# A change to a kernel

A Trainium2 kernel in Tile. Each change is traced through the code before it is run; then its result is given, and at the end why.

## The inputs

From the reference program:

~~~python
D_MODEL = 1024
BATCH = 1
SEQ = 1024
DEPTH = 1
RET_HEADS = 4
RET_DK = 128
RET_DV = 128
RET_CHUNK = 128
RET_FWD_DECAY_OFFSET = 5.0
RET_BWD_DECAY_OFFSET = 5.5
RET_THETA_BASE = 10000.0
DIFF_HEADS = 4
DIFF_DH = 64
DIFF_DV = 2 * DIFF_DH
Q_BLOCK = 128
N_BUCKETS = 32
MAX_DISTANCE = 128
N_EXPERTS = 16
EXPERT_FF = 1024
CAPACITY_FACTOR = 2
NORM_EPS = 1e-6
RET_QK_W = RET_HEADS * RET_DK
RET_V_W = RET_HEADS * RET_DV
DIFF_QK_W = DIFF_HEADS * DIFF_DH
DIFF_V_W = DIFF_HEADS * DIFF_DV
N_BRANCHES = 2
IN_SIZES = (RET_QK_W, RET_QK_W, RET_V_W, RET_V_W,
            DIFF_QK_W, DIFF_QK_W, DIFF_QK_W, DIFF_QK_W, DIFF_V_W,
            D_MODEL, D_MODEL)
IN_COLS = sum(IN_SIZES)
kernel_name = 'hybrid_retention_diffattn_ec_moe'
_drawn_inputs = setup_inputs
def setup_inputs(seed: int = 0) -> dict:
    key = jax.random.key(seed)
    ks = jax.random.split(key, 24)
    f32 = jnp.float32
    nrm = lambda k, shape, s: jax.random.normal(k, shape, f32) * s
    gain = lambda k, shape: 1.0 + 0.02 * jax.random.normal(k, shape, f32)
    L, D = DEPTH, D_MODEL
    return {
        'x': nrm(ks[0], (BATCH, SEQ, D), 1.0),
        'c': nrm(ks[1], (BATCH, D), 1.0),
        'w_ada': nrm(ks[2], (L, D, 6 * D), D ** -0.5),
        'b_ada': nrm(ks[3], (L, 6 * D), 0.01),
        'norm_mix_g': gain(ks[4], (L, D)),
        'w_in': nrm(ks[5], (L, D, IN_COLS), D ** -0.5),
        'ret_gn_g': gain(ks[6], (L, RET_V_W)),
        'diff_subln_g': gain(ks[7], (L, DIFF_DV)),
        'lambda_q1': nrm(ks[8], (L, DIFF_DH), 0.1),
        'lambda_k1': nrm(ks[9], (L, DIFF_DH), 0.1),
        'lambda_q2': nrm(ks[10], (L, DIFF_DH), 0.1),
        'lambda_k2': nrm(ks[11], (L, DIFF_DH), 0.1),
        'w_ret_out': nrm(ks[12], (L, RET_V_W, D), RET_V_W ** -0.5),
        'w_diff_out': nrm(ks[13], (L, DIFF_V_W, D), DIFF_V_W ** -0.5),
        'w_o': nrm(ks[14], (L, D, D), D ** -0.5),
        'rel_bias': nrm(ks[15], (N_BUCKETS, DIFF_HEADS), 0.5),
        'norm_ffn_g': gain(ks[16], (L, D)),
        'w_router': nrm(ks[17], (L, D, N_EXPERTS), D ** -0.5),
        'w_exp_gate': nrm(ks[18], (L, N_EXPERTS, D, EXPERT_FF), D ** -0.5),
        'w_exp_up': nrm(ks[19], (L, N_EXPERTS, D, EXPERT_FF), D ** -0.5),
        'w_exp_down': nrm(ks[20], (L, N_EXPERTS, EXPERT_FF, D), EXPERT_FF ** -0.5),
        'final_g': gain(ks[21], (D,)),
    }
def setup_inputs(seed=0):
    import zlib
    import numpy as np
    out = dict(_drawn_inputs(seed))
    spreads = {}
    factors = {'b_ada': 3.06,
     'norm_mix_g': 3.633,
     'ret_gn_g': 4.72,
     'diff_subln_g': 6.559,
     'lambda_q1': 3.116,
     'lambda_k1': 8.0,
     'lambda_q2': 8.0,
     'norm_ffn_g': 3.662,
     'final_g': 2.749}
    for name, (base, spread) in spreads.items():
        noise = np.random.default_rng([zlib.crc32(name.encode()), seed]).standard_normal(out[name].shape)
        drawn = base * np.exp(spread * noise) if base else spread * noise
        out[name] = __import__('jax').numpy.asarray(drawn.astype(out[name].dtype))
    for name, factor in factors.items():
        out[name] = (out[name] * factor).astype(out[name].dtype)
    return out
~~~

## The kernel

This version passes the check below. Parts that the changes do not touch are left out, as marked.

~~~python
import math
from contextlib import ExitStack
import numpy as np
import concourse.bass as bass
import concourse.tile as tile
from concourse import mybir
from concourse._compat import with_exitstack
F32 = mybir.dt.float32
F32R = mybir.dt.float32r
BF = mybir.dt.bfloat16
I32 = mybir.dt.int32
I16 = mybir.dt.int16
AF = mybir.ActivationFunctionType
OP = mybir.AluOpType
AX = mybir.AxisListType
PSUM = bass.MemoryType.PSUM
# ... lines 17 to 26 left out
C_TRI, C_IOTA, C_PIDX, C_KDF, C_KDB, C_QDF, C_QDB, C_G, C_N = (
# ... lines 28 to 34 left out
def shape_constants():
    i = np.arange(128, dtype=_f)
    t = np.zeros((128, C_N), _f)
    t[:, C_TRI:C_TRI + 128] = i[:, None] < i[None, :]
# ... lines 39 to 62 left out
def lay_out(w):
# ... lines 64 to 81 left out
    def col(v, n=8):
        return np.asarray(v).reshape(n, 128).T
# ... lines 84 to 97 left out
def encoder_block(ctx: ExitStack, tc: tile.TileContext, a, out, lim=99, tap=None):
    nc = tc.nc
    V, A, G, T, SY = nc.vector, nc.scalar, nc.gpsimd, nc.tensor, nc.sync
# ... lines 101 to 103 left out
    def mm(o, l, r, start, stop):
        T.matmul(o, l, r, start=start, stop=stop)
    def mm3(o, lh, ll, rh, rl, start, stop):
        mm(o, lh, rh, start, False)
        mm(o, lh, rl, False, False)
        mm(o, ll, rh, False, stop)
    def split(hi, lo, src, eng=V):
        A.activation(hi, src, AF.Copy)
# ... lines 112 to 114 left out
    def rsqrt(pool, v, n, tg):
        i = pool.tile([128, n], I32, name=tg + "_i")
        V.tensor_scalar(i[:], v.bitcast(I32), 1, None, op0=OP.logical_shift_right)
        m = pool.tile([128, n], F32, name=tg + "_m")
# ... lines 119 to 121 left out
        t = pool.tile([128, n], F32, name=tg + "_t")
        y = pool.tile([128, n], F32, name=tg + "_y", bufs=2)
# ... lines 124 to 132 left out
    def rms(pool, q, tg, n=1, meanwhile=None):
        v = pool.tile([128, n], F32, name=tg + "_v", bufs=3)
        V.tensor_scalar(v[:], q, 1.0 / D, EPS, op0=OP.mult, op1=OP.add)
        y = pool.tile([128, n], F32, name=tg + "_y", bufs=3)
        A.activation(y[:], v[:], AF.Sqrt)
        m = pool.tile([128, n], F32, name=tg + "_m", bufs=3)
# ... lines 139 to 148 left out
    def defer(n, f):
        later.append((clock[0] + n, f))
# ... lines 151 to 159 left out
    cp = ctx.enter_context(tc.tile_pool(name="cp", bufs=1))
# ... lines 161 to 164 left out
    for half in range(2):
        src += [a["w_out"][j] for j in range(8)]
        for tg in range(2):
# ... lines 168 to 179 left out
    class Weights:
# ... lines 181 to 186 left out
        def ring(self, pool, tag, n=1, once=0):
            self.rings.append((pool, tag, n, [], once))
        def load(self, most=99):
            while self.loads < len(src) and most:
                for pool, tag, n, q, once in self.rings:
                    if len(q) < n:
                        break
                    if q[0] < self.splits and not once:
                        q.pop(0)
# ... lines 196 to 198 left out
                q.append(self.loads)
# ... lines 200 to 204 left out
        def split_to(self, n, eng=None):
            eng = eng or self.eng
            while self.splits < min(n, self.loads, self.end):
# ... lines 208 to 210 left out
                split(h[:], l[:], self.raw.pop(i)[:], self.other(i) or eng)
# ... lines 212 to 219 left out
        def take(self, n=1, ahead=True):
            self.held = self.taken
            self.split_to(self.held + (HL if ahead else n))
            r = [self.hl.pop(self.taken + i) for i in range(n)]
            self.taken += n
            return r
    W = Weights()
    W.end = len(src)
    W.ring(ws, "raw", 2)
    evctx = ctx.enter_context(ExitStack())
    evp = evctx.enter_context(tc.tile_pool(name="evp", bufs=2))
    RIGHT = "right"
    sctx = ctx.enter_context(ExitStack())
    sp = sctx.enter_context(tc.tile_pool(name="sp", bufs=1, side=RIGHT))
# ... lines 234 to 248 left out
    ident = idt[:]
    tab = cp.tile([128, C_N], F32, name="tab")
    aff = cp.tile([128, 8, 16], F32, name="aff")
# ... lines 252 to 268 left out
    pp = pctx.enter_context(tc.tile_pool(name="pp", bufs=2, space=PSUM))
# ... lines 270 to 285 left out
    def x_root(t, n=2):
        for u in range(n):
            junk = sp.tile([128, 1024], BF, name="junk", bufs=2)
            A.activation(junk[:], xt(t + u), AF.Square, accum_out=ssq[:, t + u:t + u + 1])
        r = rms(sp, ssq[:, t:t + n], "xr%d" % n, n)
        for u in range(n):
            dg[t + u] = sp.tile([128, 128], F32, name="dg", bufs=4)
            V.tensor_scalar(dg[t + u][:], ident, r[:, u:u + 1], None, op0=OP.mult)
    def x_turn(t):
        p = pp.tile([128, 8, 128], F32, name="big")
        for k in range(8):
            mm(p[:, k, :], xt(t)[:, k * 128:(k + 1) * 128], dg[t][:], True, True)
        return p
    def x_keep(t, p):
# ... lines 300 to 302 left out
        else:
            A.activation(o, p[:], AF.Copy)
    wac = {}
    def seeds(j):
        wac[j] = [sp.tile([128, 2, 128], F32, name="ac", bufs=4) for u in range(2)]
        for k in range(2):
            A.activation(wac[j][k][:], wa[j][:, k], AF.Copy, scale=sc[:, k:k + 1])
# ... lines 310 to 317 left out
    def mod_cols(j):
        p = pp.tile([128, 512], F32, name="t")
        for m in range(2):
            mm(p[:, m:m + 1], wac[j][0][:, m, :], ones[:, 0:1], True, True)
# ... lines 322 to 324 left out
        for u in range(2):
            s = slice(u * 512, u * 512 + 512)
            A.activation(xT[:, j, s], xT[:, j, s], AF.Identity, scale=A1[:, j:j + 1], bias=B1[:, j:j + 1])
            A.activation(hH[:, j, s], xT[:, j, s], AF.Copy)
# ... lines 329 to 335 left out
    W.load()
    load_wa(1)
    W.ring(sp, "xt", once=4)
    W.load()
# ... lines 340 to 343 left out
    for t in range(NT):
# ... lines 345 to 351 left out
        if t >= 6:
            W.split_to(t - 5, G)
# ... lines 354 to 365 left out
    pa[0] = [pp.tile([128, 512], F32, name="mm")[:] for u in range(2)]
    for i in range(1, 3):
        p = pp.tile([128, 2, 512], F32, name="big")
# ... lines 369 to 382 left out
    W.split_to(3)
    first = W.take(3, ahead=False)
# ... lines 385 to 391 left out
    for j in range(8):
        main(j, 0 if j else 2)
        if j + 2 < 8:
# ... lines 395 to 402 left out
            elif j < 5:
                wq.append(load_w(*order[j - 1]))
            if j == 1:
                W.split_to(4)
# ... lines 407 to 414 left out
        if j == 4:
            p = pp.tile([128, 512], F32, name="t")
            mm(p[0:4, :], rb[:], oh[:], True, True)
            uo = sp.tile([4, 512], F32, name="xt", bufs=4)
            A.activation(uo[:], p[0:4, :], AF.Copy)
            SY.dma_start(us[:], uo[:])
        if j == 6:
            tri = cp.tile([128, 128], BF, name="tri")
            G.tensor_copy(tri[:], tab[:, C_TRI:C_TRI + 128])
            for u in range(2):
                V.scalar_tensor_tensor(lj[:], lt[:, 2 * u], 1.0, lt[:, 2 * u + 1], op0=OP.mult, op1=OP.mult,
                                       accum_out=ls[:, u:u + 1])
            A.activation(ls[:], ls[:], AF.Exp)
# ... lines 428 to 433 left out
    def finish():
        while done:
            done.pop(0)()
    def proj_T(evac):
        (hi, lo), = W.take(ahead=False)
        for half in range(2):
            s = slice(half * 512, half * 512 + 512)
            p = pp.tile([128, 512], F32, name="mm")
            for g in range(4):
                if g == 1 or half == 0 and g == 3:
                    W.split_to(min(W.held + 3, W.splits + 1))
# ... lines 445 to 449 left out
                if g == 3:
                    done.append(lambda p=p, half=half: evac(p, half))
                yield
    def proj_N(evac):
        hl2 = W.take(2, ahead=False)
        for t2 in range(4):
            p = pp.tile([128, 2, 256], F32, name="mm")
            for u in range(2):
                s = slice((t2 * 2 + u) * 128, (t2 * 2 + u) * 128 + 128)
                for g in range(2):
                    if u == 0 and g == 0:
                        finish()
                    if t2 < 2 and u == 1 and g == 0:
                        W.split_to(W.held + 3 + t2)
# ... lines 464 to 467 left out
                    if u and g:
                        done.append(lambda p=p, t2=t2: evac(p, t2))
                    yield
    def evac_qk(i):
        f = 0.125 if i < 4 else 1.0
        dst = qs if i < 4 else ks
        def go(p, half):
            oh_ = evp.tile([128, 512], F32R, name="ev0")
            ol_ = evp.tile([128, 512], F32R, name="ev1")
            A.activation(oh_[:], p[:], AF.Copy, scale=f)
            V.scalar_tensor_tensor(ol_[:], p[:], f, r32(oh_[:]), op0=OP.mult, op1=OP.subtract)
            s = slice(half * 512, half * 512 + 512)
# ... lines 480 to 495 left out
    tiles = {}
    def evac_r(n, c):
        def go(p, t2):
            o = evp.tile([128, 2, 256], F32, name="ev0")
            if n in "vg":
                A.activation(o[:], p[:], AF.Copy)
            else:
                f = KSCALE if n == "k" else 1.0
                t1 = evp.tile([128, 2, 2, 2, 64], F32, name="ev1")
                for u in range(2):
                    t = t2 * 2 + u
                    px = p[:, u, :].rearrange("p (h d) -> p h d", h=4)
                    cb = tiles["cst"][:, t, None, 0:64].to_broadcast([128, 4, 64])
                    sb = tiles["cst"][:, t, None, 64:128].to_broadcast([128, 4, 64])
# ... lines 510 to 520 left out
    def gen_d():
        W.lazy = 3
        for i in range(3):
            o = xT[:, 2 * i:2 * i + 2, :].bitcast(F32R)
            for half in range(2):
                c = slice(half * 512, half * 512 + 512)
                A.activation(o[:, 0, c], pa[i][half], AF.Copy, scale=0.125)
                V.scalar_tensor_tensor(o[:, 1, c], pa[i][half], 0.125, r32(o[:, 0, c]), op0=OP.mult, op1=OP.subtract)
# ... lines 529 to 535 left out
    def gen_mod():
        SY.dma_start(bs[:], bass.AP(tensor=us.tensor, offset=us.offset, ap=[[512, 4], [0, 128], [1, 511]]))
        for m in range(4):
            ac = pp.tile([128, 1024], F32, name="big")
# ... lines 540 to 542 left out
            for k2 in range(4):
                w = wq.pop(0)
# ... lines 545 to 552 left out
                if n < 16:
                    wq.append(load_w(*order[n]))
                yield
            yield
            for u in range(2):
                p = pp.tile([128, 512], F32, name="t")
                mm(p[0:1, :], ones[:, 0:1], al[:, u * 512:(u + 1) * 512], True, True)
# ... lines 560 to 562 left out
    def weave(main, sides):
        sides = list(sides)
        i = j = 0
        for _ in main:
            i += 1
            tick()
            while sides:
                g, ns, nm = sides[0]
                if j * nm >= i * ns:
# ... lines 572 to 574 left out
                if next(g, g) is g:
                    sides.pop(0)
                    i = j = 0
        for g, ns, nm in sides:
            for _ in g:
# ... lines 580 to 582 left out
    def gen_attn():
        nonlocal ap_
        sctx.close()
        ap_ = actx.enter_context(tc.tile_pool(name="ap", bufs=1, side=RIGHT))
# ... lines 587 to 591 left out
        def load_h(h):
# ... lines 593 to 595 left out
            G.tensor_copy(strip[:, 0:768], far[:, 0, h:h + 1].to_broadcast([128, 768]))
            G.tensor_copy(strip[:, 1152:1920], far[:, 1, h:h + 1].to_broadcast([128, 768]))
            kk = []
            for s in range(2):
# ... lines 600 to 602 left out
                kk.append(kt)
# ... lines 604 to 610 left out
        def load_q(h, q2):
            qq = []
            for l in range(2):
# ... lines 614 to 617 left out
                qq.append(q)
# ... lines 619 to 625 left out
        def scores(i):
# ... lines 627 to 631 left out
            for s in range(2):
                p = pp.tile([128, 1024], F32, name="big")
                for f in range(2):
                    for l in range(2):
                        mm(p[:, f * 512:(f + 1) * 512], qq[l][:, s, b * 128:(b + 1) * 128],
                           kk[s][:, f * 512:(f + 1) * 512], l == 0, l == 1)
                ps.append(p)
            return ps
        def soft(i, s, p):
# ... lines 641 to 645 left out
            V.tensor_tensor_reduce(e[:], p[:], strip[:, 896 - 128 * qb:1920 - 128 * qb], scale=1.0,
                                   scalar=-3.0e38, op0=OP.add, op1=OP.max, accum_out=m[:])
            V.tensor_scalar(m[:], m[:], -1.0, None, op0=OP.mult)
            return e, m
        def expo(em):
            e, m = em
            z = ap_.tile([128, 1], F32, name="z", bufs=4)
            A.activation(e[:], e[:], AF.Exp, bias=m[:], accum_out=z[:])
            return e, z
        def combine(pr):
            rr = []
            for s, (e, z) in enumerate(pr):
                r = ap_.tile([128, 1], F32, name="r", bufs=4)
                V.reciprocal(r[:], z[:])
                rr.append(r)
            V.tensor_tensor(rr[1][:], rr[1][:], nlam[:], op=OP.mult)
            (e0, _), (e1, _) = pr
            A.activation(e0[:], e0[:], AF.Copy, scale=rr[0][:])
            V.scalar_tensor_tensor(e0[:], e1[:], rr[1][:], e0[:], op0=OP.mult, op1=OP.add)
            return e0
        at = {}
        def turn(i, e0, u):
# ... lines 668 to 671 left out
            p = pp.tile([128, 4, 128], F32, name="t")
            for k in range(4):
                T.transpose(p[:, k, :], e0[:, (u * 4 + k) * 128:(u * 4 + k + 1) * 128], ident)
            o = slice(b * 128, b * 128 + 128)
            split(at[h, q2][u][0][:, :, o], at[h, q2][u][1][:, :, o], p[:])
        def pv(i):
            h, q2, _ = i
            vh, vl = hd[h][2:4]
            p = pp.tile([128, 512], F32, name="t")
# ... lines 681 to 684 left out
            A.activation(y[:], p[:, 0:256], AF.Copy)
            defer(2, lambda: SY.dma_start(yds[h, :, q2 * 256:(q2 + 1) * 256], y[:]))
        its = [(h, q2, b) for h in range(4) for q2 in range(4) for b in range(2)]
# ... lines 688 to 720 left out
    def gen_ret():
        nonlocal rp
        actx.close()
        rp = rctx.enter_context(tc.tile_pool(name="rp", bufs=1, side=RIGHT))
# ... lines 725 to 739 left out
        for u in range(8):
            y = yq.pop(0)
            if u + 2 - 1 < 8:
                yq.append(load_y(u + 2 - 1))
            A.activation(y[:], y[:], AF.Square)
            yield
            p = pp.tile([128, 512], F32, name="t")
            mm(p[0:1, :], ones[:, 0:1], y[:], True, True)
            sr = rp.tile([1, 512], F32, name="lg", bufs=2)
            A.activation(sr[:], p[0:1, :], AF.Copy)
# ... lines 750 to 761 left out
        def norm_load(u):
            y = load_y(u)
            z = rp.tile([128, 512], F32, name="lg", bufs=2)
            SY.dma_start(z[:], bass.AP(tensor=ssd.tensor, offset=ssd.offset + 4096 + u * 512, ap=[[0, 128], [1, 512]]))
            nl[u] = y, z
        def norm_apply(u):
            y, z = nl.pop(u)
# ... lines 769 to 793 left out
        def decayed(o):
            vd = rp.tile([128, 4, 2, 128], F32, name="vd")
            v3 = o["v"][:].rearrange("p (h e) -> p h e", h=4)
            for f, cc in ((0, C_KDF), (1, C_KDB)):
                G.tensor_tensor(vd[:, :, f, :], v3, tab[:, cc:cc + 4, None].to_broadcast([128, 4, 128]), op=OP.mult)
# ... lines 799 to 816 left out
        side = norm_all()
        for n in range(7, -1, -1):
# ... lines 819 to 821 left out
            p = pp.tile([128, 4, 2, 128], F32, name="big")
# ... lines 823 to 825 left out
            next(side, None)
            yield
            A.activation(st[n][:, :, 0, :], p[:, :, 0, :], AF.Copy)
# ... lines 829 to 834 left out
            next(side, None)
# ... lines 836 to 839 left out
        for _ in side:
            yield
        def last(n, y):
            p = pp.tile([128, 4, 128], F32, name="t")
            for h in range(4):
                T.transpose(p[:, h, :], y[:, h, :], ident)
            yo = rp.tile([128, 512], F32, name="yo")
            A.activation(yo[:], p[:].rearrange("p h e -> p (h e)"), AF.Copy)
            defer(2, lambda: SY.dma_start(yrs[:, :, n * 128:(n + 1) * 128].rearrange("h e c -> e h c"),
                                         yo[:].rearrange("p (h e) -> p h e", h=4)))
        def turned(o):
            th, tl = {}, {}
            for x in "kq":
                p = pp.tile([128, 4, 128], F32, name="t")
                for h in range(4):
                    T.transpose(p[:, h, :], o[x][:, h * 128:(h + 1) * 128], ident)
                th[x] = rp.tile([128, 4, 128], F32R, name="th" + x)
                tl[x] = rp.tile([128, 4, 128], F32R, name="tl" + x)
                split(th[x][:], tl[x][:], p[:])
            return th, tl
        prev = None
        tt = turned(nxt)
        for n in range(8):
# ... lines 863 to 874 left out
            p = pp.tile([128, 4, 128], F32, name="t")
# ... lines 876 to 888 left out
            pc = pp.tile([128, 4, 2, 128], F32, name="big")
# ... lines 890 to 897 left out
            pi = pp.tile([128, 4, 128], F32, name="t")
# ... lines 899 to 902 left out
            A.activation(y[:], pi[:], AF.Copy)
# ... lines 904 to 911 left out
            if n < 7:
                tt = turned(nxt)
# ... lines 914 to 932 left out
    def evac_g(i):
        def go(p, half):
            o = evp.tile([128, 512], F32, name="ev0")
            A.activation(o[:], p[:], AF.Sigmoid)
            defer(2, lambda: SY.dma_start(gts[i, :, half * 512:half * 512 + 512], o[:]))
# ... lines 938 to 941 left out
    def load_br(half):
        s = slice(half * 512, half * 512 + 512)
        raws = {}
        def load(nm, sr):
            for u in range(2):
                raw = op1.tile([128, 8, 128], F32, name="ml%d" % (u + 2) if half == 0 and nm == "d" else "yraw%d" % u)
                raws[nm, u] = raw[:].rearrange("p a b -> p (a b)").rearrange("p (a b) -> p a b", a=2)
                SY.dma_start(raws[nm, u], sr[u * 2:u * 2 + 2, :, s].rearrange("h e c -> e h c"))
        def parts(nm):
            hh = [op1.tile([128, 2, 512], F32R, name="yh%s%d" % (nm, u)) for u in range(2)]
            ll = [op1.tile([128, 2, 512], F32R, name="yl%s%d" % (nm, u)) for u in range(2)]
            for u in range(2):
                split(hh[u][:], ll[u][:], raws.pop((nm, u)))
                yield
            br[nm] = (hh, ll)
        load("r", yrs)
        if half == 0:
            load("d", ydn)
        for u in range(2 if half else 6):
            yield
        yield from parts("r")
        if half:
# ... lines 964 to 968 left out
    def load_gates(half, j):
        g = op1.tile([128, 1024], F32, name="gt%d" % (j % 2))[:].rearrange("p (b c) -> p b c", b=2)
        for u in range(2):
            SY.dma_start(g[:, u], gts[u * 8 + j, :, half * 512:half * 512 + 512])
        gq[half, j] = g
    br = {}
    octx = ctx.enter_context(ExitStack())
    def gen_br():
        nonlocal op1
        rctx.close()
        op1 = octx.enter_context(tc.tile_pool(name="op1", bufs=1, side=RIGHT))
# ... lines 980 to 982 left out
    def gen_main():
        W.eng = G
# ... lines 985 to 987 left out
        W.eng = V
    weave(gen_main(), [(gen_mod(), 25, 82), (gen_attn(), 107, 117), (gen_ret(), 126, 116), (gen_br(), 10, 8)])
    W.lazy = 0
# ... lines 991 to 1003 left out
    W.ahead()
    e1 = ctx.enter_context(tc.tile_pool(name="e1", bufs=1))
    pp = ctx.enter_context(tc.tile_pool(name="pq", bufs=1, space=PSUM))
    ep = ctx.enter_context(tc.tile_pool(name="ep", bufs=1, side=RIGHT))
    o2ctx = ctx.enter_context(ExitStack())
    op2 = o2ctx.enter_context(tc.tile_pool(name="op2", bufs=1, side=RIGHT))
    B2 = ep.tile([128, 1024], F32, name="ga2")
# ... lines 1011 to 1013 left out
    sq2 = op2.tile([128, 3], F32, name="sq2")
    wr2 = op2.tile([128, 8, 16], F32, name="wr2")
    rb2 = op2.tile([128, 16], F32, name="rb2")
    c2 = op2.tile([128, 2, 8], F32, name="c2")
    wrt = None
    def rows_in():
        nonlocal wrt
        SY.dma_start(ga1[:], bcast_rows(modrow[0:1, :]))
        SY.dma_start(B2[:], bcast_rows(modrow[1:2, :]))
        for u in range(2):
            SY.dma_start(c2[:, u], modrow[1 + u].rearrange("(k p) -> p k", p=128))
        SY.dma_start(A2[:], bcast_rows(modrow[2:3, :]))
        gf = op2.tile([128, 1024], F32, name="xr", bufs=2)
        SY.dma_start(gf[:], bcast_rows(a["rows"][4:5, :]))
        wrt = op2.tile([128, 8, 16], F32, name="xr", bufs=2)
        SY.dma_start(wrt[:].rearrange("p k e -> p (k e)"), a["w_router"])
        return gf
    def router_in():
        V.scalar_tensor_tensor(c2[:, 1], c2[:, 1], 1.0, cols[:, 33:41], op0=OP.add, op1=OP.mult)
        V.tensor_scalar(wrt[:], wrt[:], -1.0, None, op0=OP.mult)
        V.tensor_tensor(wr2[:], wrt[:], c2[:, 1, :, None].to_broadcast([128, 8, 16]), op=OP.mult)
        bT = ep.tile([128, 8, 128], F32, name="xg")
        A.activation(bT[:], c2[:, 0, :, None].to_broadcast([128, 8, 128]), AF.Copy)
        yield
        p = pp.tile([128, 512], F32, name="t", bufs=2)
        for k in range(8):
            mm(p[:, 0:16], bT[:, k, :], wrt[:, k, :], k == 0, k == 7)
        V.tensor_copy(rb2[:], p[:, 0:16])
    xq = {}
    ends = []
    def load_xr(t):
# ... lines 1045 to 1050 stand in the diff
        xr = xq.pop(t)
        x1 = ep.tile([128, 1024], F32, name="xh%d" % (t % 2))
        parts = [slice(0, 512), slice(512, 1024)] if final else [slice(0, 1024)]
        for i, c in enumerate(parts):
# ... lines 1055 to 1080 stand in the diff
            G.tensor_tensor(h2[:], x1[:], A2[:], op=OP.mult)
        yield 1
        if not quick:
            V.tensor_scalar(sq, sq, 1.0 / D, EPS, op0=OP.mult, op1=OP.add)
            r = rsqrt(op2, sq, 1, "hr%d" % (t % 2))[:]
        p = pp.tile([128, 512], F32, name="t", bufs=2)
        for k in range(8):
            mm(p[:, 0:16], x1T[:, k, :], wr2[:, k, :], k == 0, k == 7)
        if quick:
            ends.append((h2, p))
            return
        yield 1
        lg = op2.tile([128, 16], F32, name="lg", bufs=3)
        V.scalar_tensor_tensor(lg[:], p[:, 0:16], r, rb2[:], op0=OP.mult, op1=OP.add)
        mx = op2.tile([128, 1], F32, name="mx", bufs=2)
        V.tensor_reduce(mx[:], lg[:], axis=AX.X, op=OP.min)
        z = op2.tile([128, 1], F32, name="z", bufs=2)
        ex = op2.tile([128, 16], F32, name="ex", bufs=2)
        A.activation(ex[:], lg[:], AF.Exp, scale=-1.0, bias=mx[:], accum_out=z[:])
        h2 = ep.tile([128, 1024], F32, name="xl%d" % (t % 2))
        V.scalar_tensor_tensor(h2[:], x1[:], r, A2[:], op0=OP.mult, op1=OP.mult)
        V.reciprocal(z[:], z[:])
        V.tensor_scalar(aff[:, t, :], ex[:], z[:], None, op0=OP.mult)
        G.tensor_tensor(h2[:], h2[:], B2[:], op=OP.add)
        if t % 2:
            tails.append([join(t - 1), 1])
        if t == 4:
            tails.append([hold(), 0])
        yield 2
        SY.dma_start(h2s[rows, :], h2[:])
    def rsqrt_at(w, y):
        v, i, m, t = (w[:, k:k + 2] for k in range(0, 8, 2))
        V.tensor_scalar(i.bitcast(I32), v.bitcast(I32), 1, None, op0=OP.logical_shift_right)
        V.tensor_scalar(m, v, -0.5, None, op0=OP.mult)
        V.tensor_scalar(y[:].bitcast(I32), i.bitcast(I32), -1.0, float(0x5F3759DF), op0=OP.mult, op1=OP.add)
        for s in range(3):
            V.tensor_tensor(t, m, y[:], op=OP.mult)
# ... lines 1118 to 1154 stand in the diff
        V.tensor_scalar(below, tab[:, C_IOTA:C_IOTA + 128], tab[:, C_PIDX:C_PIDX + 1], None, op0=OP.is_lt)
        V.memset(cnt[:], 0.0)
        pay = ep.tile([128, 8, 2, 5], BF, name="pay2")
        G.tensor_copy(pay[:, :, :, 0], tab[:, C_G:C_G + 8, None].to_broadcast([128, 8, 2]))
        G.tensor_copy(pay[:, :, :, 1], tab[:, C_PIDX:C_PIDX + 1, None].to_broadcast([128, 8, 2]))
        return pay
    def spread(*which):
        p = pp.tile([128, 512], F32, name="t", bufs=2)
        for i, (t, e) in enumerate(which):
            T.transpose(p[:, i * 128:i * 128 + 128], aff[:, t, e:e + 1].to_broadcast([128, 128]), ident)
        return p
    def comparing(e, n, b, o, sr=None, m=None):
        w = n * 128
        m = below if m is None else m
        if n:
            for u in range(2):
                yield 0
                V.tensor_scalar(o[:, u, 0:w], sr, aff[:, n + u, e:e + 1], None, op0=OP.is_ge, op1=OP.add,
                                accum_out=cnt[:, e, n + u, 3:4])
        yield 0
        b = b()
        j = o[:, 0, w:w + 256]
        x = aff[:, n, e:e + 1]
        V.tensor_scalar(j, b, x, None, op0=OP.is_gt, op1=OP.add, accum_out=cnt[:, e, n, 0:1])
        V.scalar_tensor_tensor(j[:, 0:128], b[:, 0:128], x, m, op0=OP.is_equal, op1=OP.mult,
                               accum_out=cnt[:, e, n, 1:2])
        yield 0
        x = aff[:, n + 1, e:e + 1]
        V.tensor_scalar(j[:, 0:128], b[:, 0:128], x, None, op0=OP.is_ge, op1=OP.add, accum_out=cnt[:, e, n + 1, 0:1])
        V.tensor_scalar(j[:, 128:256], b[:, 128:256], x, None, op0=OP.is_gt, op1=OP.add,
                        accum_out=cnt[:, e, n + 1, 1:2])
        V.scalar_tensor_tensor(j[:, 0:128], b[:, 128:256], x, m, op0=OP.is_equal, op1=OP.mult,
                               accum_out=cnt[:, e, n + 1, 2:3])
        if n:
            yield 1
            q = pp.tile([128, 512], F32, name="t", bufs=2)
            for g in range(n):
                for u in range(2):
                    mm(q[:, g:g + 1], o[:, u, g * 128:g * 128 + 128], onb[:, 0:1], u == 0, u == 1)
            V.tensor_scalar(cnt[:, e, 0:n, 2 + n // 2], q[:, 0:n], -1.0, 256.0, op0=OP.mult, op1=OP.add)
    def compare(*args):
        for _ in comparing(*args):
            pass
    def level(to, c):
        for w in range(2):
            p = pp.tile([128, 512], F32, name="t", bufs=2)
            for k in range(4):
                T.transpose(p[:, k * 128:k * 128 + 128], c[:, w * 4 + k:w * 4 + k + 1].to_broadcast([128, 128]), ident)
            A.activation(to[:, w * 512:w * 512 + 512], p[:], AF.Copy)
# ... lines 1204 to 1211 left out
    rows_of_aff = {}
    def join(n):
        if n == 4:
            p = spread((4, 0), (5, 0), (4, 1), (5, 1))
            yield 1
            for e in range(2):
                A.activation(rows_of_aff[e][:, 512:768], p[:, e * 256:e * 256 + 256], AF.Copy)
            return
        for e in range(2):
            p = spread(*((t, e) for t in (n, n + 1, 0, 1)[:n + 2]))
            o = ep.tile([128, 2, 512], BF, name="xg")
            yield 1
            yield from comparing(e, n, lambda: p[:, 0:256], o, p[:, 256:512])
            yield 1
    def hold():
        for e in range(2):
            rows_of_aff[e] = op2.tile([128, 1024], F32, name="xr", bufs=2)
            p = spread(*((t, e) for t in range(4)))
            yield 1
            A.activation(rows_of_aff[e][:, 0:512], p[:], AF.Copy)
    tails = []
    def step_tails():
        for e in list(tails):
# ... lines 1235 to 1237 left out
            while True:
                n = next(e[0], None)
# ... lines 1240 to 1248 left out
    for half in range(2):
        mh = [op1.tile([128, 2, 512], F32R, name="mh%d" % j) for j in range(4)]
        ml = [op1.tile([128, 2, 512], F32R, name="ml%d" % j) for j in range(4)]
        def merge(j, p):
            g = gq.pop((half, j))
# ... lines 1254 to 1259 left out
        for j in range(8):
            (hi, lo), = W.take()
            p = pp.tile([128, 2, 512], F32, name="big", bufs=3)
            if j < 7:
                load_gates(half, j + 1)
            for u, nm in enumerate("rd"):
                for k in range(4):
                    c = slice((u * 4 + k) * 128, (u * 4 + k + 1) * 128)
                    mm3(p[:, u], hi[:, c], lo[:, c], br[nm][0][k // 2][:, k % 2], br[nm][1][k // 2][:, k % 2], k == 0, k == 3)
                if u == 0 and m1:
                    jj, pp_ = m1.pop()
                    m2.append((jj, merge(jj, pp_)))
                elif u and m2:
                    merge2(*m2.pop())
                step_tails()
                if j == 0 and u == 0:
                    W.load()
            m1.append((j, p))
            if half == 0 and j == 2:
                gf = rows_in()
            if half == 0 and j == 4:
                V.scalar_tensor_tensor(A2[:], A2[:], 1.0, gf[:], op0=OP.add, op1=OP.mult)
                onb = e1.tile([128, 128], BF, name="onb")
                G.memset(onb[:], 1.0)
                cand = e1.tile([128, 5, 7, 16], I16, name="cand")
                SY.dma_start(cand[:].rearrange("p i j e -> p (i j e)"), a["k_cand"])
                W.ring(e1, "eraw", 10)
                W.load(4)
            if half == 0 and j == 6:
                router = router_in()
                next(router)
                pay2 = first_in()
            if half == 0 and j == 7:
                next(router, None)
        if half == 0:
            more = load_br(1)
# ... lines 1296 to 1302 stand in the diff
            if half and tg:
                for u in range(2):
                    load_xr(6 + u)
                side_tile = pp.tile([128, 1024], F32, name="big", bufs=3)
            lag = 2 if half and tg else 1
            held = []
            for k in range(8 + lag):
                if k == 4 and m2:
                    merge2(*m2.pop())
                if k < 8:
                    held += W.take(ahead=False)
                    if not (half and tg and k > 5):
                        W.split_to(W.held + HL - lag)
                if k == 0 and m1:
                    jj, pp_ = m1.pop()
                    m2.append((jj, merge(jj, pp_)))
                for u, kk in ((0, k), (1, k - lag)):
                    if 0 <= kk < 8:
                        pc = held[kk]
                        c = slice((tg * 2 + u) * 128, (tg * 2 + u) * 128 + 128)
                        for f in range(2):
                            w = slice(f * 512, f * 512 + 512)
                            mm3(ps[u][:, w], mh[kk // 2][:, kk % 2, c], ml[kk // 2][:, kk % 2, c], pc[0][:, w], pc[1][:, w], kk == 0, kk == 7)
                if half and tg and k - lag > 0 and (k - lag) % 2:
                    for nm in "hl":
                        W.ring(op1, "m%s%d" % (nm, (k - lag) // 2))
                    W.load()
                step_tails()
                if k == 3 and not (half and tg):
                    for u in range(2):
# ... lines 1333 to 1341 stand in the diff
                    g = out_tile(t, ps[u])
                    tails.append([g, next(g) - 1])
    while tails:
        step_tails()
    out_end()
    if tap and "aff" in tap:
        SY.dma_start(tap["aff"], aff[:])
        SY.dma_start(tap["h2"], h2s[:])
    XG, GT, IX, AC, AT = {}, {}, {}, {}, {}
    slots, pays = {}, {}
    def rank(e):
        slots[e] = ep.tile([128, 8], F32, name="rk%d" % e)
        pays[e] = pay2[:, :, e]
        V.tensor_reduce(slots[e][:], cnt[:, e], axis=AX.X, op=OP.add)
    def pick(e, eng, pool, tag):
        o = pool.tile([128, 8, 128], BF, name=tag)
        if eng is V:
            V.tensor_tensor(o[:], side[0][:, None, C_IOTA:C_IOTA + 128].to_broadcast([128, 8, 128]),
                            slots[e][:, :, None].to_broadcast([128, 8, 128]), op=OP.is_equal)
        else:
            for g in range(8):
                eng.tensor_scalar(o[:, g], tab[:, C_IOTA:C_IOTA + 128], slots[e][:, g:g + 1], None, op0=OP.is_equal)
        yield
        p = pp.tile([128, 512], F32, name="t", bufs=2)
        for g in range(8):
            mm(p[:, 0:5], o[:, g], pays[e][:, g], g == 0, g == 7)
        ix = ep.tile([128, 1], I32, name="ix", bufs=3)
        s = ep.tile([128, 8], F32, name="sl", bufs=3)
        V.tensor_copy(s[:, 0:5], p[:, 0:5])
        V.scalar_tensor_tensor(ix[:], p[:, 0:1], 128.0, s[:, 1:2], op0=OP.mult, op1=OP.add)
        V.tensor_tensor(s[:, 6:7], p[:, 3:4], s[:, 4:5], op=OP.add)
        V.tensor_tensor(s[:, 7:8], p[:, 2:3], s[:, 6:7], op=OP.add)
        IX[e], GT[e] = ix, s
        XG[e] = ep.tile([128, 1024], F32, name="xg", bufs=1)
        G.indirect_dma_start(out=XG[e][:], out_offset=None, in_=h2s[:],
                             in_offset=bass.IndirectOffsetOnAxis(ap=ix[:, :1], axis=0))
    for pool, nm in ((op1, "yraw1"), (op1, "gt1"), (ep, "xh1"), (ep, "xl1")):
        W.ring(pool, nm)
# ... lines 1380 to 1397 stand in the diff
    SY.dma_start(ga2[:], bcast_rows(modrow[3:4, :]))
    ep3 = ctx.enter_context(tc.tile_pool(name="ep3", bufs=1, side=RIGHT))
    for pool, nm in ((ep3, "er0"), (ep3, "er1")):
        W.ring(pool, nm)
    W.load()
    X = [ep.tile([128, 8, 128], F32R, name=nm) for nm in ("xh0", "xl0")]
    ep2 = ctx.enter_context(tc.tile_pool(name="ep2", bufs=1, side=RIGHT))
    ep4 = None
    def choose():
        nonlocal ep4
        tctx = ctx.enter_context(ExitStack())
        tkp = tctx.enter_context(tc.tile_pool(name="tkp", bufs=1, side=RIGHT))
        m2 = [tkp.tile([128, 2, 13, 16], BF, name="m2%d" % i) for i in range(2)]
        for i in range(2):
            G.memset(m2[i][:, :, 0:5, :], 0.0)
        bits = aff[:].bitcast(I32)
        up = tkp.tile([128, 8, 16], I32, name="up")
        V.tensor_scalar(up[:], bits, 15, None, op0=OP.logical_shift_right)
        key = tkp.tile([128, 8, 16], I16, name="key")
        V.tensor_copy(key[:], up[:])
        low = tkp.tile([128, 8, 16], I32, name="low")
        V.tensor_scalar(low[:], bits, 0x7FFF, None, op0=OP.bitwise_and)
        kf = tkp.tile([128, 8, 16], F32, name="kf")
        for part in range(2):
            m = tkp.tile([128, 8, 16], I16, name="m", bufs=2)
            V.memset(m[:, 7], 0)
            for it in range(5):
                c = cand[:, it]
                if it:
                    c = tkp.tile([128, 7, 16], I16, name="c", bufs=2)
                    V.tensor_tensor(c[:], cand[:, it], m[:, 7:8, :].to_broadcast([128, 7, 16]), op=OP.add)
                o = tkp.tile([128, 7, 8, 16], BF, name="o")
                V.tensor_tensor(o[:], key[:, None].to_broadcast([128, 7, 8, 16]),
                                c[:, :, None, :].to_broadcast([128, 7, 8, 16]), op=OP.is_ge)
                yield
                p = pp.tile([128, 512], F32, name="t", bufs=2)
                for g in range(8):
                    mm(p[:, 0:112], onb[:], o[:, :, g, :], g == 0, g == 7)
# ... lines 1436 to 1440 left out
            if part == 0:
                V.tensor_tensor(kf[:], up[:], m[:, 7:8, :].to_broadcast([128, 8, 16]), op=OP.subtract)
# ... lines 1443 to 1445 left out
        pay = e1.tile([128, 8, 16, 5], BF, name="cand")
        G.tensor_copy(pay[:, :, :, 0], tab[:, C_G:C_G + 8, None].to_broadcast([128, 8, 16]))
        G.tensor_copy(pay[:, :, :, 1], tab[:, C_PIDX:C_PIDX + 1, None].to_broadcast([128, 8, 16]))
        load_pay(pay, aff[:], tkp, G)
        ge = tkp.tile([128, 2, 8, 16], BF, name="ge")
        th = m[:, 7:8, :].to_broadcast([128, 8, 16])
# ... lines 1452 to 1458 left out
        p = pp.tile([128, 512], F32, name="t", bufs=2)
        mm(p[:, 0:256], tri[:], ge[:].rearrange("p f g e -> p (f g e)"), True, False)
        mm(p[:, 0:256], onb[:], m2[0][:, :, 4:12, :], False, False)
        mm(p[:, 128:256], onb[:], m2[0][:, 0, 12:13, :].to_broadcast([128, 8, 16]), False, True)
# ... lines 1463 to 1465 left out
        slot = aff[:].rearrange("p g e -> p (g e)")
# ... lines 1467 to 1469 left out
        for e in range(2, E):
            slots[e] = aff[:, :, e]
            pays[e] = pay[:, :, e]
        tctx.close()
        ep4 = ctx.enter_context(tc.tile_pool(name="ep4", bufs=1, side=RIGHT))
    def turn(sr, to, w):
        h, l = to
        p = pp.tile([128, 4, 128], F32, name="t", bufs=2)
        for k in range(4):
            T.transpose(p[:, k, :], sr[:, (w * 4 + k) * 128:(w * 4 + k + 1) * 128], ident)
        split(h[:, w * 4:w * 4 + 4], l[:, w * 4:w * 4 + 4], p[:])
    def turn_a(e):
        AT[e] = [ep4.tile([128, 8, 128], F32R, name=nm) for nm in ("ah", "al")]
# ... lines 1483 to 1485 left out
    s0 = W.splits
    W.other = lambda i: G if i < s0 + 16 and (i - s0) % 2 == 0 else None
    def product(get, at, ahead=()):
        p = pp.tile([128, 1024], F32, name="big", bufs=3)
        xx = get()
        for k in range(8):
            for f in at.get(k, ()):
                f()
            for u in range(ahead[k] if ahead else 0):
                next(extra, None)
            (hi, lo), = W.take()
# ... lines 1497 to 1510 left out
    for u in range(0):
        next(extra)
# ... lines 1513 to 1515 left out
    pg = product(lambda: X, {1: [lambda: next(nxt, None)], 4: [lambda: next(nxt, None)]}, AH[0:8])
    pd = None
    for e in range(E - 1):
        at = {1 if e == 0 else 0: [lambda: silu(e, pg)]}
        if pd is not None:
            at.setdefault(1, []).append(lambda: scatter(e - 1, pd))
        at[5] = [lambda: turn(XG[e + 1], X, 0)]
        pu = product(lambda: X, at, AH[8:16] if e == 0 else ())
        nxt = pick(e + 2, G, ep2, "oh") if e + 2 < E else iter(())
        pg = product(lambda: X, {0: [lambda: turn(XG[e + 1], X, 1)], 1: [lambda: times(e, pu)],
                                 6: [lambda: turn_a(e)], 4: [lambda: e and next(nxt, None)]}, AH[16:24] if e == 0 else ())
        if e + 2 < E:
            pd = product(lambda: AT[e], {2: [lambda: next(nxt, None)], 5: [lambda: e or next(nxt, None)]})
    z = E - 1
    mg = ep2.tile([128, 8], F32, name="mg")
    oh2 = ep.tile([128, 8, 128], F32R, name="xg")
# ... lines 1532 to 1539 left out
    def rows_back():
        nonlocal fg
        src.extend(acc[t * 128:(t + 1) * 128, :] for t in range(8))
        W.load()
# ... lines 1544 to 1553 left out
    xo = [W.raw[W.end + t] for t in range(8)]
    px = {}
    def f_mm(t):
        px[t] = pp.tile([128, 1024], F32, name="big", bufs=3)
        for s in fs:
            mm(px[t][:, s], oh2[:, t], yh[:, s], True, False)
            mm(px[t][:, s], oh2[:, t], yl[:, s], False, True)
# ... lines 1561 to 1567 left out
    sq, rr = {}, {}
    def square(t):
        if t % 2 == 0:
            sq[t // 2] = ep2.tile([128, 2], F32, name="fs", bufs=4)
        jk2 = ep3.tile([128, 1024], F32, name="er%d" % (t % 2))
        A.activation(jk2[:], xo[t][:], AF.Square, accum_out=sq[t // 2][:, t % 2:t % 2 + 1])
        if t % 2:
            rr[t // 2] = y = ep2.tile([128, 2], F32, name="fr_y", bufs=3)
            A.activation(y[:], sq[t // 2][:], AF.Sqrt, scale=1.0 / D, bias=eps[:])
    def root(j):
        y = rr[j]
        m = ep2.tile([128, 2], F32, name="fr_m", bufs=3)
        V.tensor_scalar(m[:], sq[j][:], -0.5 / D, -0.5 * EPS, op0=OP.mult, op1=OP.add)
# ... lines 1581 to 1588 left out
    def f_sum(t, other=iter(())):
        for s in fs:
            V.tensor_tensor(xo[t][:, s], px[t][:, s], xo[t][:, s], op=OP.add)
            next(other, None)
        square(t)
    def f_out(t, other=iter(())):
        r = rr[t // 2][:, t % 2:t % 2 + 1]
        if t in (1, 3):
            A.activation(xo[t][:], xo[t][:], AF.Copy, scale=r)
            G.tensor_tensor(xo[t][:], xo[t][:], fg[:], op=OP.mult)
        else:
            V.scalar_tensor_tensor(xo[t][:], xo[t][:], r, fg[:], op0=OP.mult, op1=OP.mult)
            next(other, None)
        SY.dma_start(out[t * 128:(t + 1) * 128, :], xo[t][:])
    def rest(g, n=9):
        for _ in zip(range(n), g):
            pass
# ... lines 1606 to 1610 left out
    for j in range(3):
        c = root(j)
        next(c)
# ... lines 1614 to 1649 left out
~~~

## The check

Each version is built for the chip and then run in the instruction-level simulator with its race detector on. The run must end, and the outputs must be finite and agree with the reference within bounds. A version can fail by a data race, a semaphore race, a deadlock, NaN or inf, wrong values, a read of memory that it has not written, or a refusal by the build. The simulator fills memory that was never written with NaN and refuses most reads of bytes that still belong to an earlier tile. Tile gives a tile its slot at its first write; tiles of one tag take their slots in the order in which the code first writes them, while other ready work may be reordered; a deadlock over slots is found when the kernel is built.

## Change 1, to the kernel above

~~~diff
--- before.py
+++ after.py
@@ -1045,6 +1045,22 @@
         xq[t] = (op1.tile([128, 1024], F32, name="gt%d" % (t % 2)) if t >= 6 else
                  op2.tile([128, 1024], F32, name="xr", bufs=2))
         SY.dma_start(xq[t][:], a["x"][t * 128:(t + 1) * 128, :])
+    xts = {}
+    def turned(t, x1, w):
+        if not w:
+            xts[t] = (op1.tile([128, 8, 128], F32, name="yraw%d" % (t % 2)) if t >= 6 else
+                      ep.tile([128, 8, 128], F32, name="xg"))
+            if t == 7:
+                xts["p"] = pp.tile([128, 8, 128], F32, name="big", bufs=3)
+        p = xts["p"][:, w * 4:w * 4 + 4] if t == 7 else pp.tile([128, 4, 128], F32, name="t", bufs=2)[:]
+        for k in range(4):
+            T.transpose(p[:, k, :], x1[:, (w * 4 + k) * 128:(w * 4 + k + 1) * 128], ident)
+        if t == 7:
+            warm(3)
+        A.activation(xts[t][:, w * 4:w * 4 + 4, :], p, AF.Copy)
+    def warm(n):
+        for u in range(n):
+            mm(side[0][:, 512:1024], onb[:], tri[:, None, :].to_broadcast([128, 4, 128]), True, True)
     def out_tile(t, ps):
         quick, final = t >= 6, t == 7
         rows = slice(t * 128, (t + 1) * 128)
@@ -1055,26 +1071,23 @@
             if quick:
                 V.tensor_tensor(ps[:, c], ps[:, c], ga1[:, c], op=OP.mult)
                 V.tensor_tensor(x1[:, c], ps[:, c], xr[:, c], op=OP.add)
+                k = 1 + i if final else 0
+                A.activation(xr[:, c], x1[:, c], AF.Square, scale=1.0 / 32, accum_out=sq2[:, k:k + 1])
                 if final:
-                    A.activation(xr[:, c], x1[:, c], AF.Square, scale=1.0 / 32, accum_out=sq2[:, 1 + i:2 + i])
+                    turned(t, x1, i)
                 continue
             V.tensor_tensor(x1[:, c], ps[:, c], ga1[:, c], op=OP.mult)
             yield 1
             G.tensor_tensor(x1[:, c], x1[:, c], xr[:, c], op=OP.add)
-        yield 1 if final else 2 if quick else 2
-        if quick:
-            sq = sq2[:, 0:1]
-        else:
+        yield 1 if quick else 2
+        if not quick:
             sq = op2.tile([128, 1], F32, name="sq", bufs=2)[:]
-        x1T = (op1.tile([128, 8, 128], F32, name="yraw%d" % (t % 2)) if quick else
-               ep.tile([128, 8, 128], F32, name="xg"))
-        for w in range(2):
-            p = pp.tile([128, 4, 128], F32, name="t", bufs=2)
-            for k in range(4):
-                T.transpose(p[:, k, :], x1[:, (w * 4 + k) * 128:(w * 4 + k + 1) * 128], ident)
-            A.activation(x1T[:, w * 4:w * 4 + 4, :], p[:], AF.Copy)
         if not final:
-            A.activation(xr[:], x1[:], AF.Square, scale=1.0 / 32 if quick else 1.0, accum_out=sq)
+            for w in range(2):
+                turned(t, x1, w)
+        x1T = xts.pop(t)
+        if not quick:
+            A.activation(xr[:], x1[:], AF.Square, accum_out=sq)
         SY.dma_start(acc[rows, :], x1[:])
         if quick:
             h2 = ep.tile([128, 1024], F32, name="xl%d" % (t % 2))
@@ -1118,37 +1131,40 @@
             V.tensor_tensor(t, t, y[:], op=OP.mult)
             V.scalar_tensor_tensor(y[:], t, 1.5, y[:], op0=OP.add, op1=OP.mult)
         return y
+    c45 = []
+    def begin_45(e):
+        o45 = (op1.tile([128, 2, 1024], BF, name="yld1") if e else ep.tile([128, 2, 1024], BF, name="xg"))[:, :, 0:768]
+        c45.append(comparing(e, 4, lambda: rows_of_aff[e][:, 512:768], o45, rows_of_aff[e][:, 0:512],
+                             side[0][:, C_TRI:C_TRI + 128]))
+        for u in range(3):
+            next(c45[e])
     def out_end():
         pb = side[0]
-        mask = pb[:, C_TRI:C_TRI + 128]
+        next(c45[0])
         V.tensor_scalar(pb[:, 256:257], sq2[:, 0:1], EPS, None, op0=OP.add)
         V.tensor_scalar(pb[:, 257:258], sq2[:, 1:2], sq2[:, 2:3], EPS, op0=OP.add, op1=OP.add)
         r = rsqrt_at(pb[:, 256:272], ep.tile([128, 2], F32, name="hr2"))
-        for u in range(2):
+        def apply(u):
             h2 = ends[u][0]
             A.activation(h2[:], h2[:], AF.Copy, scale=r[:, u:u + 1])
             G.tensor_tensor(h2[:], h2[:], B2[:], op=OP.add)
             SY.dma_start(h2s[(6 + u) * 128:(7 + u) * 128, :], h2[:])
-        o45 = ep.tile([128, 2, 768], BF, name="xg")
-        c45 = comparing(0, 4, lambda: rows_of_aff[0][:, 512:768], o45, rows_of_aff[0][:, 0:512], mask)
-        for u in range(3):
-            next(c45, None)
+        apply(0)
+        warm(13)
         lg = op2.tile([128, 2, 16], F32, name="lg2")
         for u in range(2):
             V.scalar_tensor_tensor(lg[:, u], ends[u][1][:, 0:16], r[:, u:u + 1], rb2[:], op0=OP.mult, op1=OP.add)
-            for w in range(0):
-                next(c45, None)
         mx = op2.tile([128, 2], F32, name="mx2")
         V.tensor_reduce(mx[:], lg[:], axis=AX.X, op=OP.min)
         z = op2.tile([128, 2], F32, name="z2")
-        ex = pb[:, 272:304].rearrange("p (u e) -> p u e", u=2)
+        ex = [ends[u][1][:, 16:32] for u in range(2)]
         for u in range(2):
-            A.activation(ex[:, u], lg[:, u], AF.Exp, scale=-1.0, bias=mx[:, u:u + 1], accum_out=z[:, u:u + 1])
-        for _ in c45:
-            pass
+            A.activation(ex[u], lg[:, u], AF.Exp, scale=-1.0, bias=mx[:, u:u + 1], accum_out=z[:, u:u + 1])
+        next(c45[0])
+        apply(1)
         V.reciprocal(z[:], z[:])
         for u in range(2):
-            V.tensor_scalar(aff[:, 6 + u, :], ex[:, u], z[:, u:u + 1], None, op0=OP.mult)
+            V.tensor_scalar(aff[:, 6 + u, :], ex[u], z[:, u:u + 1], None, op0=OP.mult)
     below = tab[:, C_TRI:C_TRI + 128]
     side = []
     def first_in():
@@ -1296,7 +1312,7 @@
             load_gates(1, 0)
         else:
             for nm in ("yhr", "ylr", "yhd", "yld"):
-                for u in range(2):
+                for u in range(1 if nm == "yld" else 2):
                     W.ring(op1, "%s%d" % (nm, u))
         for tg in range(2):
             ps = [pp.tile([128, 1024], F32, name="big", bufs=3) for u in range(2)]
@@ -1333,9 +1349,11 @@
                         load_xr(half * 4 + tg * 2 + u)
                 if more:
                     next(more, None)
-                if half and tg and k == 6:
+                if half and tg and k == 5:
                     A.activation(side_tile[:, 0:256], tab[:, 0:256], AF.Copy)
                     side.append(side_tile)
+                if half and tg and k in (5, 6):
+                    begin_45(k - 5)
                 if k == 7 or k == 7 + lag:
                     u = int(k > 7)
                     t = half * 4 + tg * 2 + u
@@ -1380,18 +1398,25 @@
     W.load()
     o = op2.tile([128, 2, 1024], BF, name="ga1")
     p67 = spread(*((6 + i % 2, i // 2) for i in range(4)))
+    warm(5)
+    next(c45[0], None)
     load_pay(pay2, aff[:, :, 0:2], op2, G)
     A.activation(rows_of_aff[1][:, 768:1024], p67[:, 256:512], AF.Copy)
     compare(0, 6, lambda: p67[:, 0:256], o, rows_of_aff[0][:, 0:768])
+    warm(12)
     rank(0)
     W.split_to(W.held + 1, G)
     for _ in pick(0, V, op2, "A2"):
         pass
+    warm(10)
     W.split_to(W.held + 1)
     W.split_to(W.held + HL, G)
-    for n in (4, 6):
-        b = rows_of_aff[1][:, n * 128:n * 128 + 256]
-        compare(1, n, lambda: b, o, rows_of_aff[1][:, 0:n * 128], side[0][:, C_TRI:C_TRI + 128])
+    for _ in c45[1]:
+        pass
+    W.ring(op1, "yld1")
+    b = rows_of_aff[1][:, 768:1024]
+    compare(1, 6, lambda: b, o, rows_of_aff[1][:, 0:768], side[0][:, C_TRI:C_TRI + 128])
+    warm(9)
     rank(1)
     o2ctx.close()
     ga2 = ep.tile([128, 1024], F32, name="ga2")
~~~

### Trace

1. Hunks in order.
 - `turned` and `warm` are new. `turned` transposes x1 halves; at t=7 they go into a new "big" tile. `warm` writes `side[0][:, 512:1024]`.
 - `out_tile`: the square moves before the first yield for t=6, and t=7 transposes per half.
 - `begin_45` starts `comparing(e, 4, ...)` in tags "xg" (e=0) and "yld1" (e=1).
 - `out_end` advances `c45[0]` by hand, and `ex` moves into PSUM columns 16:32 of the logit tiles.
 - "yld1" leaves the weight rings until later, and `side` is filled at k=5 instead of 6.
 - The tail finishes `c45[0]` after `p67` and `c45[1]` after the e=0 pick.

2. PSUM budget. "big" is 4096 bytes, 2 banks, times 3, which is 6 banks; "t" is 2 banks. The total of 8 is unchanged. At t=7, `xts["p"]` is a fourth "big" beside `ps[0]`, `ps[1]` and `side_tile`. Does it deadlock? `ps[0]` belongs to t=6. Its last readers are the multiply and add in `out_tile(6)`, written at k=7. `out_tile(7)` is created at k=9, so the new tile takes the slot of `ps[0]` while `ps[1]` and `side_tile` stay live. Nothing that frees `ps[0]` depends on t=7. No cycle.

3. Transposes at t=7. For i=0 the writes go to `p[:, 0:4]`, 2048 bytes, the first bank; for i=1 the second bank. ACT copies each half into `xts[7]`, tag "yraw1". `x1[:, c]` is written by V before each set. `x1T = xts.pop(t)` finds it, and t=6 and t<6 reach `turned` through `if not final`. The copy reads `p` as an access pattern in both branches.

4. `warm` operands. The stationary operand is `onb`, bf16 [128,128]; the moving one is `tri[:, None, :]` broadcast to 4x128, which is 512 columns and one bank. The output is 2-D and the input 3-D. `mm(p[:, 128:256], onb, m2[0][:, 0, 12:13, :].to_broadcast(...))` has that form and builds. `tri` is filled at j=6 of the loop that calls `main`, `onb` at half 0, j=4; both precede k=5 of the last pass. The first `warm` is inside `out_tile(7)` at k=9, after `side.append` at k=5.

5. Does `warm` collide with readers of `side[0]`? Mask, iota and the scratch 256:272 lie in columns 0:511, bank 0 of the tile; `warm` writes 512:1023, bank 1. The Trainium skill's PSUM page says different banks do not collide. Nobody reads the warm columns, and all warm writes are TensorE on one row tile with start=True. No race.

6. Is `rows_of_aff[e]` ready when `begin_45` evaluates it? The body of `step_tails` is partly left out; `[g, next(g) - 1]` and `[hold(), 0]` show a countdown. t=4 is created at k=7 of tg=0. k=8: add, yield 2. tg=1: k=0 counts; k=1 transposes; k=2 logits; k=3 aff and the append of `hold`. k=4: `rows_of_aff[0]` is made. k=5: its 0:512 copy, then `rows_of_aff[1]` is made. k=6: the e=1 copy. `begin_45(0)` runs at k=5 and `begin_45(1)` at k=6, both after `step_tails()`. It fits exactly, with no spare step.

7. The other reads of `begin_45`: three `next` calls run the two `is_ge` operations on `aff[:, 4]` and `aff[:, 5]`. t=5 is one step behind t=4, so `aff[:, 5]` is written at k=4. `join(4)` is appended there, spreads at k=5 and copies 512:768 at k=6. The lambda for b is evaluated no earlier than `out_end`, so those columns exist by then.

8. Tag "xg", one buffer. x1T of t=5 is written at k=2 and read by the logit matmuls at k=3. `o45` for e=0 takes the slot at k=5. t=6 and t=7 use "yraw", and `join(4)` uses no "xg". The next "xg" is `XG[0]` in `pick(0, ...)`. Has `c45[0]` ended by then? The call in `out_end` before the norms does the b part; the one after Exp does the n+1 part and stops at `yield 1`; the `next(c45[0], None)` after `p67` does the matmuls and the count. It ends before the pick, and before `rank(0)` reads `cnt`.

9. Tag "yld1". Its old tile, [128,2,512] F32R, is 4096 bytes; the new one, 2*1024*2, is 4096. Its last readers are the `mm3` calls of half 1, j loop. `range(1 if nm == "yld" else 2)` keeps weights out of it, and `W.ring(op1, "yld1")` comes only after `for _ in c45[1]`. No weight load can take the slot between the two partial runs. Slices reach 768, and j is 512:768, inside the tile.

10. Tag "t", two slots. t=6 leaves `ends[0][1]` live from k=9. t=7 then needs only one "t", its logits, because its transposes use "big". In `out_end` no "t" is created: the q tile sits behind `yield 1`, not crossed there. Then `p67` takes one slot and q the other, after the last `tensor_scalar` reads of ex. `compare(0, 6)` needs q while `p67` may be live; the q of `c45[0]` has been read by then. No cycle.

11. `ex` in PSUM columns 16:32: ACT writes fp32, V reads it with an SBUF scalar. The logits at 0:16 were read into `lg` before. ACT and V share the bank, but Exp depends on `mx`, which depends on `lg`, and the result is read after; Tile orders same-bank pairs. The mask operand is in PSUM while b for n=4 and for (1,6) is SBUF; with `p67` in PSUM the mask is `below` in SBUF. One PSUM tensor each.

12. `sq2`: t=6 writes column 0, t=7 columns 1 and 2, all with scale 1/32. `out_end` adds the same three. `apply(0)` and `apply(1)` both run before the gather of `h2s`. Values do not change.

13. Weight flow: one ring slot is absent for a while. `split_to` is bounded by `self.loads`, and ten "eraw" slots plus the seven other "yh" and "yl" slots remain. The body of `load` is partly left out; nothing printed requires the eighth.

14. Weighing: no fault was found. The riskiest access is the early read of `rows_of_aff[1][:, 0:512]` at k=6, closed by `step_tails()` standing before `begin_45(k - 5)`. Next is the fourth "big" tile, closed by the reads of `ps[0]` at k=7. The forecast is a pass.

Verdict before the run: it passes the check (chance of passing: 85 in 100).

### Result

The version passed the check.

## Why change 1 passed

A near version deadlocked:

~~~text
DeadlockException: Deadlock detected!
Tile t_9947 (needed by I-9948, InstMatmult from kernel.py::105) is waiting for a slot of tag 't' (without tag= or offset=, a tile's tag is its name) of pool 'pq' (bufs=2); all of that tag's slots are held by t_9857, t_9894.
Tile yhr0_10059 (needed by I-10060, InstDMACopy from kernel.py::201) is waiting for a slot of tag 'yhr0' (without tag= or offset=, a tile's tag is its name) of pool 'op1' (bufs=1); all of that tag's slots are held by yhr0_9398.
If the tiles on a line above must be live at the same time, raise bufs= for their tag or give some of them another tag.
  line 1673, in kernel: r = run_bass_kernel_spmd(build(arrays), [arrays], core_ids=[0])
[cut]
~~~

From that version to this one:

~~~diff
--- before.py
+++ after.py
@@ -1161,6 +1161,5 @@
         for u in range(2):
             A.activation(ex[u], lg[:, u], AF.Exp, scale=-1.0, bias=mx[:, u:u + 1], accum_out=z[:, u:u + 1])
-        for _ in c45[0]:
-            pass
+        next(c45[0])
         apply(1)
         V.reciprocal(z[:], z[:])
@@ -1401,4 +1400,5 @@
     p67 = spread(*((6 + i % 2, i // 2) for i in range(4)))
     warm(5)
+    next(c45[0], None)
     load_pay(pay2, aff[:, :, 0:2], op2, G)
     A.activation(rows_of_aff[1][:, 768:1024], p67[:, 256:512], AF.Copy)
~~~

The tightest place is tag "t" of pool `pq`, with two slots. After the last tiles, both logit tiles in `ends` stay live, because `ex = [ends[u][1][:, 16:32] for u in range(2)]` keeps the exponentials in them until the last `V.tensor_scalar(aff[:, 6 + u, :], ...)`. The generator `comparing` creates its own "t" tile `q` after its `yield 1`.

In the near version `for _ in c45[0]: pass` ran past that yield inside `out_end`. The matmul into `q` needed a slot. The slots would be freed only by the reads of `ex`, which the code writes after the read of `q`. That the scheduler did not move them ahead of it is inferred from the deadlock. The message reports that `t_9947`, first written by the matmul of `mm` at line 105, waits for a slot of tag "t" while `t_9857, t_9894` hold both. It does not name the tiles' roles; by the code they are likely `q` and the two logit tiles. The `yhr0` wait is likely a weight load stuck behind the same cycle.

This version calls `next(c45[0])` there, which stops at `yield 1`. The generator ends with `next(c45[0], None)` after `p67`. By then `ex` has been read, `p67` holds one slot and `q` takes the other, before `pick(0, ...)` reuses "xg" and `rank(0)` reads `cnt`. The slot count follows from the code; the wait rule comes from the message.

On a chip. No chip run of this version is shown, and a pass in the simulator leaves that open.

The trace in hindsight. Step 10 decided it: "the q tile sits behind `yield 1`, not crossed there", and `p67` and `q` fit in two slots; step 8 counts the `next` calls correctly. Steps 6, 7 and 13 rest on left-out lines of `step_tails` and `load`. In step 7, "spreads at k=5" is a guess: with `[join(t - 1), 1]` and the countdown that step 6 assumes, it would be k=6, and the copy k=7 instead of k=6. The columns would still be there for `out_end`, since `while tails` drains first. The pass settles the early reads of `rows_of_aff`, the fourth "big" tile and the missing ring slot for this build and simulator run.

To carry over. When a generator that allocates a PSUM tile is advanced earlier or later by hand, count at each `next` which tiles of that tag are still to be read, including ones newly used as scratch such as `ex`, and see whether their last reads have to come after the new tile's first write, by a dependency or by an engine's fixed order.
